# A change to a kernel

A Trainium2 kernel in raw Bass. Each change is traced through the code before it is run; then its result is given, and at the end why.

## The inputs

From the reference program:

~~~python
D_MODEL = 1024
BATCH = 1
SEQ = 1024
DEPTH = 2
HEAD_DIM = 64
A_HEADS = D_MODEL // 4 // HEAD_DIM
A_WIDTH = A_HEADS * HEAD_DIM
B_HEADS = D_MODEL // 2 // (2 * HEAD_DIM)
B_QK = B_HEADS * 2 * HEAD_DIM
B_V = B_HEADS * 2 * HEAD_DIM
C_WIDTH = D_MODEL // 4
MIX_WIDTH = A_WIDTH + B_V + C_WIDTH
IN_COLS = 3 * A_WIDTH + 2 * B_QK + B_V + 3 * C_WIDTH
SPLITS = (A_WIDTH, 2 * A_WIDTH, 3 * A_WIDTH,
          3 * A_WIDTH + B_QK, 3 * A_WIDTH + 2 * B_QK, 3 * A_WIDTH + 2 * B_QK + B_V,
          3 * A_WIDTH + 2 * B_QK + B_V + C_WIDTH, 3 * A_WIDTH + 2 * B_QK + B_V + 2 * C_WIDTH)
DILATED_PATTERNS = ((128, 1), (512, 4), (2048, 16))
Q_BLOCK = 128
CONV_WIDTH = 3
D_FF = ((8 * D_MODEL // 3 + 127) // 128) * 128
ROPE_THETA = 500000.0
ROPE_FRACTION = 4
NORM_EPS = 1e-6
SUBLN_EPS = 1e-5
kernel_name = "hybrid_dilated_diffattn_shortconv_block"
_drawn_inputs = setup_inputs
def setup_inputs(seed: int = 0) -> dict:
    key = jax.random.key(seed)
    ks = jax.random.split(key, 16)
    def nrm(k, shape, scale):
        return jax.random.normal(k, shape, jnp.float32) * scale
    return {
        "x": nrm(ks[0], (BATCH, SEQ, D_MODEL), 1.0),
        "positions": jnp.tile(jnp.arange(SEQ, dtype=jnp.int32)[None, :], (BATCH, 1)),
        "norm_mix_g": 1.0 + nrm(ks[1], (DEPTH, D_MODEL), 0.05),
        "w_in": nrm(ks[2], (DEPTH, D_MODEL, IN_COLS), D_MODEL ** -0.5),
        "lambda_q1": nrm(ks[3], (DEPTH, HEAD_DIM), 0.1),
        "lambda_k1": nrm(ks[4], (DEPTH, HEAD_DIM), 0.1),
        "lambda_q2": nrm(ks[5], (DEPTH, HEAD_DIM), 0.1),
        "lambda_k2": nrm(ks[6], (DEPTH, HEAD_DIM), 0.1),
        "subln_g": 1.0 + nrm(ks[7], (DEPTH, 2 * HEAD_DIM), 0.05),
        "conv_mix_w": nrm(ks[8], (DEPTH, CONV_WIDTH, C_WIDTH), CONV_WIDTH ** -0.5),
        "w_out": nrm(ks[9], (DEPTH, MIX_WIDTH, D_MODEL), MIX_WIDTH ** -0.5),
        "norm_ffn_g": 1.0 + nrm(ks[10], (DEPTH, D_MODEL), 0.05),
        "w_up": nrm(ks[11], (DEPTH, D_MODEL, 2 * D_FF), D_MODEL ** -0.5),
        "conv_ffn_w": nrm(ks[12], (DEPTH, CONV_WIDTH, D_FF), CONV_WIDTH ** -0.5),
        "w_down": nrm(ks[13], (DEPTH, D_FF, D_MODEL), D_FF ** -0.5),
        "final_g": 1.0 + nrm(ks[14], (D_MODEL,), 0.05),
    }
def setup_inputs(seed=0):
    import zlib
    import numpy as np
    out = dict(_drawn_inputs(seed))
    spreads = {}
    factors = {}
    for name, (base, spread) in spreads.items():
        noise = np.random.default_rng([zlib.crc32(name.encode()), seed]).standard_normal(out[name].shape)
        drawn = base * np.exp(spread * noise) if base else spread * noise
        out[name] = __import__('jax').numpy.asarray(drawn.astype(out[name].dtype))
    for name, factor in factors.items():
        out[name] = (out[name] * factor).astype(out[name].dtype)
    return out
~~~

## The kernel

This version passes the check below. Parts that the changes do not touch are left out, as marked.

~~~python
import math
from contextlib import ExitStack
import numpy as np
import concourse.bass as bass
import concourse.mybir as mybir
P = 128
D_MODEL = 1024
SEQ = 1024
DEPTH = 2
HEAD_DIM = 64
A_UNITS = D_MODEL // 4 // P
B_UNITS = D_MODEL // 2 // P
# ... lines 13 to 15 left out
KT = D_MODEL // P
QB = SEQ // P
HALF = 512
# ... lines 19 to 28 left out
MIX_UNITS = A_UNITS + B_UNITS + C_UNITS
ATTENDING = A_UNITS + B_UNITS
LAYER_TILES = 4 * MIX_UNITS + 3 * F_TILES
TILES = DEPTH * LAYER_TILES
# ... lines 33 to 39 stand in the diff
         ("S1", "T1", 2))
PRODUCTS = len(STEADY)
MADE = [(x, k) for x in ("B11", "B21", "B22", "B12", "T3", "T2", "T4") for k in range(D_MODEL // 2 // P)]
# ... lines 43 to 54 left out
LAY = V_SUBLN_SCALED + 1
V_FFN_G, V_NEXT_G = LAY, LAY + KT
V_SUBLN = V_NEXT_G + KT
# ... lines 58 to 79 left out
FINAL = ATTENDING - 1
EARLY, OPENED = (0, 1, 2), (3, 4)
LATE = (5, 6, 7)
LATE_ORDER = ((5, 0), (6, 0), (7, 0), (7, 1), (6, 1), (5, 1))
NARROW = "narrow"
OUT_TILES = EARLY + OPENED + (NARROW,) + LATE + (LATE[0],)
OUT_ORDER = OPENED + EARLY + LATE
# ... lines 87 to 110 left out
    for layer in range(DEPTH):
# ... lines 112 to 146 left out
def build(nc, x_t, positions, stream, vectors, first_g, rope, identity, causal, dilation, out_t):
# ... lines 148 to 154 left out
    with ctx:
        def sbuf(name, shape, dtype=f32):
            return ctx.enter_context(nc.sbuf_tensor(name, shape, dtype))
        def sem(name):
            return ctx.enter_context(nc.semaphore(name))
        def shared(*tensors):
            with ExitStack() as scope:
                return [scope.enter_context(nc.sbuf_tensor(*tensor)) for tensor in tensors]
# ... lines 163 to 170 left out
        (x_hi, x_lo, prob, k_lo, v_cur, v_next, heads, rstd_all, cos_t, sin_t, dilated_mask, causal_mask) = shared(
            ("x_hi", [P, KT, SEQ], f32r), ("x_lo", [P, KT, SEQ], f32r), ("prob", [P, 2, 2, SEQ], f32),
            ("k_lo", [P, 2, SEQ], f32r), ("v_cur", [P, QB, P], f32), ("v_next", [P, SEQ], f32),
            ("heads", [P, QB, P], f32), ("rstd_all", [P, SEQ], f32), ("cos_t", [P, SEQ], f32),
            ("sin_t", [P, SEQ], f32), ("dilated_mask", [P, SEQ], f32), ("causal_mask", [P, SEQ], bf16))
# ... lines 176 to 183 left out
        eye, ones = sbuf("eye", [P, P]), sbuf("ones", [P, P])
        padded = sbuf("padded", [P, PAD + SEQ])
        vec = sbuf("vec", [P, DEPTH, NV])
# ... lines 187 to 193 left out
        ps = ctx.enter_context(nc.psum_tensor("ps", [P, 8, HALF], f32))
# ... lines 195 to 202 left out
        lam, lam_exp = heads[:, 6, 0:2 * DEPTH], heads[:, 7, 0:2 * DEPTH]
        place, angle, turns = (heads[:, n, :] for n in range(2, 5))
        sine, cosine = heads[:, 0, :], heads[:, 1, :]
        squares = ((q_next[:, :], k_next[:, :], v_next[:, :], v_cur[:, :, :].rearrange("p b d -> p (b d)"),
# ... lines 207 to 212 stand in the diff
        low, high = slice(0, HEAD_DIM), slice(HEAD_DIM, P)
        halves_of_t = (slice(0, HALF), slice(HALF, SEQ))
        def bank(b, n=1):
            return ps[:, b:b + n, :].rearrange("p b t -> p (b t)")
        PROJ, SCORE, TURNED, HEAD = 0, 2, 6, 7
        DOWN = SCORE + 2
# ... lines 219 to 224 stand in the diff
        OPEN_BANKS = {OPENED[0]: (PROJ, PROJ + 1), OPENED[1]: (SCORE, SCORE + 2)}
        def groups(i, dilated):
            return [(j, b, min(4, i + 1 - b)) for j in ((1, 0) if dilated else (0,)) for b in range(0, i + 1, 4)]
        def half_added(layer, m, t):
            return (layer + 1) * ADDS - (2 - t) * KT + m + 1
# ... lines 230 to 233 left out
        def gain_of(layer, column, m):
            return vec[:, layer, column + m:column + m + 1]
# ... lines 236 to 249 left out
        half_done, evac_done = sem("half_done"), sem("evac_done")
        down_done, add_done = sem("down_done"), sem("add_done")
        block_raw, block_hi, block_ready = sem("block_raw"), sem("block_hi"), sem("block_ready")
        product_done, first_kept, combined = sem("product_done"), sem("first_kept"), sem("combined")
        xn_ready, b_hi_ready, b_lo_ready = sem("xn_ready"), sem("b_hi_ready"), sem("b_lo_ready")
        t1_made, t1_lo_ready = sem("t1_made"), sem("t1_lo_ready")
        tables_saved, tables_back = sem("tables_saved"), sem("tables_back")
        squares_ready, pairs_ready = [sem(f"squares_ready{t}") for t in range(2)], sem("pairs_ready")
        partial_ready, sum_done = sem("partial_ready"), sem("sum_done")
        zeros_ready = sem("zeros_ready")
        diag_ready, spread_done, rstd_ready = sem("diag_ready"), sem("spread_done"), sem("rstd_ready")
        next_ready, hi_kept, cur_ready = sem("next_ready"), sem("hi_kept"), sem("cur_ready")
# ... lines 262 to 270 left out
        final_hi, final_lo = sem("final_hi"), sem("final_lo")
        penultimate_hi, penultimate_lo = sem("penultimate_hi"), sem("penultimate_lo")
        value_ready, hi_ready, mix_ready = sem("value_ready"), sem("hi_ready"), sem("mix_ready")
# ... lines 274 to 279 stand in the diff
            return w[:, at // 2, (at % 2) * HALF_TILE:(at % 2 + 1) * HALF_TILE]
        def made(layer, x, k):
# ... lines 282 to 286 left out
        def raw(x, k):
            return x_raw[x][:, k, :] if x in x_raw else bank(CHAIN[k])
        def raw_block(layer, n):
            at, first = 0, layer * (len(plan) // DEPTH) + ATTENTION_TILES
# ... lines 291 to 318 left out
        def _(sp):
            last_in = {}
            def load(n):
                layer, kind, which, s = plan[n]
                base, place = layer * LAYER_TILES, stages[s]
                if s in last_in:
                    sp.wait_ge(stage_free, last_in[s] + 1)
                last_in[s] = n
                if s >= W_SLOTS:
                    sp.wait_ge(top_done, 2 * (layer + 1) * ATTENDING * QB)
# ... lines 329 to 334 left out
                else:
                    columns = slice(which * P, (which + 1) * P)
                    rows = place.rearrange("p (u n) -> p u n", n=P)
                    first, some = base + out_rows_tile(0), MIX_UNITS - 1
# ... lines 339 to 343 left out
            def save_h(layer):
                for m in range(KT):
                    sp.wait_ge(add_done, half_added(layer - 1, m, 1))
                    sp.dma_start(saved_h[m * P:(m + 1) * P, :], h[:, m, :]).then_inc(h_saved[m], 16)
            def load_h(layer):
                for n, m in enumerate(MIX_ORDER + (FINAL,)):
                    if m in SPLIT_BY_POOL:
                        sp.wait_ge(mix_by_pool, layer * len(SPLIT_BY_POOL) + n + 1)
                    elif m == C1:
                        sp.wait_ge(mix_lo_done, layer + 1)
                    else:
                        sp.wait_ge(conv_done, (layer + 1) * C_UNITS)
                        sp.wait_ge(next_ready, 2 * (layer + 1) * ATTENDING)
                    rows = slice(m * P, (m + 1) * P)
                    sp.dma_start(h[:, m, :], (saved_h if layer else x_t)[rows, :]).then_inc(h_back[m], 16)
            def load_x(t, m):
                rows = x_t[m * P:(m + 2) * P, halves_of_t[t]].rearrange("(k p) t -> p k t", p=P)
                sp.dma_start(h[:, m:m + 2, halves_of_t[t]], rows).then_inc(x_in[t][m // 2], 16)
            def load_tables(layer):
                sp.wait_ge(product_done, layer * LAYER_PRODUCTS)
                for n, table in enumerate((cos_t, sin_t)):
                    sp.dma_start(table[:, :], saved_tables[n, :, :]).then_inc(tables_back, 16)
                sp.wait_ge(stage_free, layer * len(plan) // DEPTH)
                sp.dma_start(causal_mask[:, :], causal).then_inc(masks_in, 16)
                sp.dma_start(dilated_mask[:, :], dilation).then_inc(masks_in, 16)
            n = 0
            for layer in range(DEPTH):
# ... lines 371 to 386 left out
                if layer == 0:
                    sp.wait_ge(tables_in, 16 * 4)
                    for m, table in enumerate((cos_t, sin_t)):
                        sp.dma_start(saved_tables[m, :, :], table[:, :]).then_inc(tables_saved, 16)
                load_h(layer)
                for _ in range(len(OUT_TILES) - 2 + 3 * F_TILES):
                    load(n)
# ... lines 394 to 402 stand in the diff
        @block.gpsimd
        def _(pool):
            seen = Seen()
            tile, block_at = [0], [0]
            def split():
                layer, kind, _, s = plan[tile[0]]
                n = tile[0] - layer * (len(plan) // DEPTH)
                tile[0] += 1
                wide = slice(0, P * len(EARLY) if kind == NARROW else D_MODEL)
# ... lines 412 to 511 left out
            def down_weights():
                tiles = staged(), staged()
                pool.sem_inc(block_raw, 4)
                for part in range(2):
                    for tile_blocks in tiles:
                        rest_of_block(tile_blocks[part])
                pool.sem_inc(stage_free, 2)
            def add_squares(rows, parts, m, other):
                combine(rows[m][:, parts], rows[m][:, parts], rows[other][:, parts], ALU.add)
            def sum_ffn(layer):
                rows = squares[1]
                for t in range(2):
                    pool.wait_ge(squares_ready[t], KT * (2 * layer + 1) + SUMMED_FFN)
                for m, other in ((0, 1), (2, 3)):
                    add_squares(rows, slice(0, SEQ), m, other)
                split()
                for m, other in ((0, 2), (0, 4)):
# ... lines 529 to 540 stand in the diff
                    pool.wait_ge(conv_done, layer * C_UNITS + 1)
                else:
                    pool.wait_ge(mix_kept, 2 * (layer * PENULTIMATE + m + 1))
# ... lines 544 to 552 left out
            for layer in range(DEPTH):
# ... lines 554 to 567 left out
                for what, n in feed_forward():
                    if what == "down":
                        down_weights()
                    elif n:
                        weights(n == 1)
                    else:
# ... lines 574 to 579 stand in the diff
            tile, half, turned, block_at = [0], [0], [0], [0]
            held = {}
            def next_tile():
# ... lines 583 to 605 left out
            def project_half(n, t, b, between={}):
                s = ready(n)
                take_bank(b)
                for k in range(KT):
                    if k in between:
                        between[k]()
                    ended = three_pass(bank(b), s, slice(k * P, (k + 1) * P), x_hi[:, k, halves_of_t[t]],
                                       x_lo[:, k, halves_of_t[t]], k == 0, k == KT - 1)
                half_ends(b, ended)
            def out_rows(n, t, b, units, start, stop, between={}):
                s = slot_of(n)
                for u in units:
# ... lines 618 to 620 left out
                    ended = three_pass(bank(b), s, slice(u * P, (u + 1) * P), hi[:, halves_of_t[t]],
# ... lines 622 to 628 left out
            def product(x, b, fresh=None):
# ... lines 630 to 632 left out
                for k in range(KT // 2):
# ... lines 634 to 639 left out
                    ended = block_pass(bank(b), n, k, hi[:, k, :], lo[:, k, :], k == 0, k == KT // 2 - 1)
# ... lines 641 to 669 left out
            def down(layer, pair):
                blocks = [next_block() for _ in range(4)]
                for m in range(KT):
# ... lines 673 to 679 left out
                    else:
                        pe.wait_ge(add_done, layer * ADDS + pair * KT + m - 1)
                    for t in range(2):
                        for f in range(2):
                            ended = block_pass(bank(DOWN + 2 * (m % 2) + t), here[f], m % (KT // 2),
                                               mix_hi[f][:, halves_of_t[t]], mix_lo[f][:, halves_of_t[t]],
                                               f == 0, f == 1)
                    ended.then_inc(down_done, 1)
            def last_down(layer):
                blocks = [next_block() for _ in range(4)]
                def part(f, m, t, b):
                    return block_pass(bank(b), blocks[m // (KT // 2) * 2 + f], m % (KT // 2),
                                      mix_hi[f][:, halves_of_t[t]], mix_lo[f][:, halves_of_t[t]], f == 0, f == 1)
                pe.wait_ge(block_ready, blocks[3] + 1)
                pe.wait_ge(mix_ready, (layer + 1) * F_TILES - 1)
                pe.wait_ge(add_done, half_added(layer, 0, 0) - 1)
                for f in range(2):
                    if f:
                        pe.wait_ge(mix_ready, (layer + 1) * F_TILES)
                    for m, b in enumerate(ROW_BANKS):
                        if f == 0 and b in ADDED_UP:
                            pe.wait_ge(combined, PRODUCTS * ((layer + 1) * F_TILES - 1) + ADDED_UP[b])
                        ended = part(f, m, 0, b)
                        if f:
# ... lines 704 to 712 stand in the diff
                    else:
                        b = ROW_BANKS[m]
                    if last and m >= len(RING):
                        pe.wait_ge(add_done, half_added(layer, m - len(RING), 1))
                    else:
                        pe.wait_ge(add_done, half_added(layer, ROW_BANKS.index(b), 0))
# ... lines 719 to 730 stand in the diff
                pe.wait_ge(squares_ready[1], KT * (2 * layer + 2))
                rows = [squares[1][p] for p in (0, OUT_ORDER.index(LATE_ORDER[4][0]), OUT_ORDER.index(LATE_ORDER[5][0]))]
                for b in range(QB // 2):
                    for row in rows:
                        ended = pe.matmul(ps[:, NORM[1], b:b + 1], row[:, HALF + b * P:HALF + (b + 1) * P], ones[:, 0:1],
                                          start=row is rows[0], stop=row is rows[-1])
                ended.then_inc(sum_done, 1)
            def spread(t):
                pe.wait_ge(diag_ready, seen(diag_ready))
                pe.matmul(bank(NORM[t]), ones[:, :], diagonal[:, halves_of_t[t]], start=True, stop=True)\
                  .then_inc(spread_done, 1)
            def start_normed(order, fed=None):
                tiles = (next_tile(), next_tile())
                banks = (PROJ, SPARE)
                def heads_of_x(i, t):
                    s, b = ready(tiles[i]), banks[i] + t
                    take_bank(b)
                    if fed is not None:
                        pe.wait_ge(add_done, half_added(fed, ROW_BANKS.index(b), 1))
                    for k in order:
                        w = slice(k * P, (k + 1) * P)
# ... lines 752 to 757 left out
                def rests_of_x(i, t):
                    for k in order:
# ... lines 760 to 762 left out
                        ended = pe.matmul(bank(banks[i] + t), w_hi[:, slot_of(tiles[i]), w], x_lo[:, k, halves_of_t[t]],
# ... lines 764 to 786 left out
            def scores(g, i):
                keys, queries = (i + 1) * P, slice(i * P, (i + 1) * P)
                for j in (1, 0):
                    if g:
                        pe.wait_ge(top_done, 2 * (g - 1) + 2 - j)
                    for n in range(0, keys, HALF):
# ... lines 793 to 795 left out
                        ended = pe.matmul(out, q_split[:, j, queries], k_lo[:, j, n:n + wide], start=False, stop=True)
                    ended.then_inc(score_done, 1)
            def turn_group(g, i, dilated, layer, u, n):
# ... lines 799 to 805 left out
                for b in range(blocks):
                    ended = pe.transpose(ps[:, TURNED, b * P:(b + 1) * P], prob[:, g % 2, j, (b0 + b) * P:(b0 + b + 1) * P],
# ... lines 808 to 810 left out
            def attend_group(g, i, dilated, layer, u, n):
# ... lines 812 to 817 left out
                for b in range(b0, b0 + blocks):
                    ended = pe.matmul(ps[:, HEAD, at:at + wide], turned_groups[count % 2][:, (b - b0) * P:(b - b0 + 1) * P],
                                      v_cur[:, b, dims], start=b == 0, stop=b == i)
                return ended
            def turn_v():
                for b in range(QB):
                    ended = pe.transpose(ps[:, IDLE[b // 4], (b % 4) * P:(b % 4 + 1) * P],
                                         v_next[:, b * P:(b + 1) * P], eye[:, :])
                ended.then_inc(v_turned, 1)
            def turn_heads(layer, u):
# ... lines 828 to 831 left out
                for b in range(QB):
                    ended = pe.transpose(ps[:, IDLE[b // 4], (b % 4) * P:(b % 4 + 1) * P],
                                         heads_of(u)[:, b, :], eye[:, :])
                ended.then_inc(heads_turned, 1)
            def attention(layer):
# ... lines 837 to 846 left out
                for u in range(ATTENDING):
                    dilated = u < A_UNITS
                    for i in range(QB):
# ... lines 850 to 904 left out
                        for m in range(len(todo)):
                            if m + 1 < len(todo):
                                turn_group(g, i, dilated, layer, u, m + 1)
                            ended = attend_group(g, i, dilated, layer, u, m)
                        ended.then_inc(head_done, 1)
            def out_projection(layer):
# ... lines 911 to 935 left out
                between = {(7, 1): {4: lambda: sum_squares(0)}, (6, 1): {2: lambda: spread(0)}}
# ... lines 937 to 940 left out
                for i, (m, t) in enumerate(LATE_ORDER):
# ... lines 942 to 946 left out
            pe.matmul(ps[:, HEAD, 0:2 * DEPTH], ones[:, :], lam[:, :], start=True, stop=True).then_inc(lam_summed, 1)
            for layer in range(DEPTH):
# ... lines 949 to 951 left out
                for what, n in feed_forward():
# ... lines 953 to 956 left out
                            first_products(layer)
                    elif n < PAIRS - 1:
# ... lines 959 to 966 stand in the diff
            turned, block_at = [0], [0]
            def head_tile(m, t, by):
                act.activation(x_hi[:, m, halves_of_t[t]], h[:, m, halves_of_t[t]], ACT.Copy, scale=by)\
                   .then_inc(x_hi_ready, 1)
            def square_tile(out, m, t):
                act.activation(out, h[:, m, halves_of_t[t]], ACT.Square).then_inc(squares_ready[t], 1)
            def keep_rstd(norm, t):
                act.wait_ge(spread_done, 2 * norm + t + 1)
                act.activation(rstd_all[:, halves_of_t[t]], bank(NORM[t]), ACT.Copy).then_inc(rstd_ready, 1)
            def prepare_loaded():
                for t in range(2):
                    for m in range(KT):
                        act.wait_ge(x_in[t][m // 2], 16)
                        head_tile(m, t, gain[:, m:m + 1])
                    for m in range(KT):
                        square_tile(squares[0][m][:, halves_of_t[t]], m, t)
            def keep_first_product(layer, f):
# ... lines 984 to 986 left out
                out = q_next[:, 0:HALF] if f else padded[:, PAD:PAD + HALF]
                act.activation(out, bank(STEADY[0][2]), ACT.Copy).then_inc(first_kept, 1)
            def prepare_ffn(layer):
# ... lines 990 to 994 left out
                def square_late(n):
# ... lines 996 to 998 left out
                    square_tile(squares[1][p][:, halves_of_t[t]] if p < KT - 1 else bank(LAST_SQUARES[t]), m, t)
                def round_rows(x):
                    for k in range(KT // 2):
# ... lines 1002 to 1005 left out
                        act.activation(x_blocks[x][0][:, k, :], raw(x, k), ACT.Copy).then_inc(b_hi_ready, 1)
# ... lines 1007 to 1014 left out
                    round_rows(x)
            def prepare_next(layer):
# ... lines 1017 to 1029 stand in the diff
                act.activation(turned_groups[turned[0] % 2][:, 0:size], ps[:, TURNED, 0:size], ACT.Copy)\
                   .then_inc(turned_out, 1)
                turned[0] += 1
            def keep_v():
                act.wait_ge(v_turned, seen(v_turned))
                flat = v_cur[:, :, :].rearrange("p b d -> p (b d)")
                for t in range(2):
                    act.activation(flat[:, halves_of_t[t]], bank(IDLE[t]), ACT.Copy).then_inc(v_kept, 1)
            def keep_mix(layer, u):
                act.wait_ge(heads_turned, seen(heads_turned))
                by = 1.0 if u < A_UNITS else gain_of(layer, V_SUBLN_SCALED, 0)
                if u >= PENULTIMATE:
                    for t in range(2):
                        act.activation(x_hi[:, u, halves_of_t[t]], bank(IDLE[t]), ACT.Copy, scale=by)\
                           .then_inc(final_hi if u == FINAL else penultimate_hi, 1)
                else:
                    if layer:
                        act.wait_ge(h_saved[u], 16 * layer)
                    for t in range(2):
                        act.activation(h[:, u, halves_of_t[t]], bank(IDLE[t]), ACT.Copy, scale=by)\
                           .then_inc(mix_kept, 1)
            def keep_first(layer):
                part = halves_of_t[0]
                act.wait_ge(first_rotated, 2 * layer + 1)
                act.activation(q_split[low, 0, part], q_next[low, part], ACT.Copy).then_inc(first_hi_kept, 1)
                act.activation(q_split[high, 1, part], q_next[high, part], ACT.Copy).then_inc(first_hi_kept, 1)
                act.wait_ge(first_rotated, 2 * layer + 2)
                act.activation(k_twice[high, 0, part], k_next[low, part], ACT.Copy).then_inc(first_hi_kept, 1)
                act.activation(k_twice[low, 1, part], k_next[high, part], ACT.Copy).then_inc(first_hi_kept, 1)
            def keep_q(attended, part=slice(0, SEQ)):
# ... lines 1060 to 1062 left out
                act.activation(q_split[low, 0, part], q_next[low, part], ACT.Copy).then_inc(hi_kept, 1)
                act.activation(q_split[high, 1, part], q_next[high, part], ACT.Copy).then_inc(hi_kept, 1)
            def cross_k(attended, part=slice(0, SEQ)):
                act.wait_ge(next_ready, 2 * attended + 2)
                act.activation(k_twice[high, 0, part], k_next[low, part], ACT.Copy).then_inc(hi_kept, 1)
                act.activation(k_twice[low, 1, part], k_next[high, part], ACT.Copy).then_inc(hi_kept, 1)
# ... lines 1069 to 1074 left out
            def keep_head(g, i, u):
# ... lines 1076 to 1078 left out
                if dilated:
                    for j in range(2):
                        act.activation(heads[:, i, HEAD_DIM * j:HEAD_DIM * (j + 1)],
                                       ps[:, HEAD, HEAD_DIM * j:HEAD_DIM * (j + 1)], ACT.Copy,
                                       scale=share[:, g % 2, j:j + 1]).then_inc(head_out, 1)
                else:
                    act.activation(heads[:, i, :], ps[:, HEAD, 0:P], ACT.Copy, scale=share[:, g % 2, 0:1])\
                       .then_inc(head_out, 1)
                    act.activation(ps[:, HEAD, P:2 * P], ps[:, HEAD, 0:P], ACT.Square,
                                   scale=share[:, g % 2, 0:1], accum_out=head_sums[:, u // FINAL, i:i + 1]).then_inc(head_out, 1)
# ... lines 1089 to 1179 left out
            act.activation(lam_exp[:, :], ps[:, HEAD, 0:2 * DEPTH], ACT.Exp).then_inc(lam_exped, 1)
            act.wait_ge(tables_free, 1)
            for head in (0, HEAD_DIM):
                for table, source in ((sin_t, sine), (cos_t, cosine)):
                    act.dma_start(table[head:head + ROPE_DIMS, :], source).then_inc(tables_in, 16)
            for layer in range(DEPTH):
                keep_rstd(2 * layer, 0)
                keep_rstd(2 * layer, 1)
# ... lines 1188 to 1190 left out
                for what, n in feed_forward():
                    if what == "up":
                        hidden(layer, n, ahead == "up")
                    elif n < PAIRS - 1:
                        down(layer, n)
                    else:
# ... lines 1197 to 1203 stand in the diff
            half, adds, sums = [0], [0], [0]
            def evacuate(t, out, b):
                dve.wait_ge(half_done, half[0] + 1)
                dve.tensor_tensor(out[:, halves_of_t[t]], bank(b), rstd_all[:, halves_of_t[t]], ALU.mult)\
                   .then_inc(evac_done, 1)
                half[0] += 1
            def add_out(layer, m, t, b):
                dve.wait_ge(h_back[m], 16 * (layer + 1))
                dve.wait_ge(half_done, half[0] + 1)
                dve.tensor_tensor(h[:, m, halves_of_t[t]], bank(b), h[:, m, halves_of_t[t]], ALU.add)\
                   .then_inc(evac_done, 1)
                half[0] += 1
            def absorb(t, order, g_of):
                for m in order:
                    dve.wait_ge(x_hi_ready, seen(x_hi_ready))
                    dve.scalar_tensor_tensor(x_lo[:, m, halves_of_t[t]], h[:, m, halves_of_t[t]], g_of(m),
                                             x_hi[:, m, halves_of_t[t]].bitcast(f32),
                                             ALU.mult, ALU.subtract).then_inc(x_lo_ready, 1)
            def add_down(m):
                dve.wait_ge(down_done, adds[0] + 1)
                dve.tensor_tensor(h[:, m, :], bank(DOWN + 2 * (m % 2), 2), h[:, m, :], ALU.add)\
                   .then_inc(add_done, 1)
                adds[0] += 1
            def add_half(t, m, b):
                dve.wait_ge(down_done, adds[0] + 1)
                dve.tensor_tensor(h[:, m, halves_of_t[t]], bank(b), h[:, m, halves_of_t[t]], ALU.add)\
                   .then_inc(add_done, 1)
                adds[0] += 1
            def rsqrt(sums, width, eps, room):
                mean, t, y = room
                dve.tensor_scalar(mean, sums, 1.0 / width, eps, ALU.mult, ALU.add).then_inc(dve_seq, 1)
# ... lines 1235 to 1238 left out
                dve.tensor_scalar(y.bitcast(i32), y.bitcast(i32), -1.0, float(0x5F3759DF), ALU.mult, ALU.add)\
                   .then_inc(dve_seq, 1)
                dve.wait_ge(dve_seq, seen(dve_seq))
                for _ in range(3):
                    dve.scalar_tensor_tensor(t, y, -0.5, mean, ALU.mult, ALU.mult).then_inc(dve_seq, 1)
                    dve.wait_ge(dve_seq, seen(dve_seq))
                    dve.tensor_tensor(t, t, y, ALU.mult).then_inc(dve_seq, 1)
                    dve.wait_ge(dve_seq, seen(dve_seq))
                    dve.scalar_tensor_tensor(y, t, 1.5, y, ALU.add, ALU.mult).then_inc(dve_seq, 1)
                    dve.wait_ge(dve_seq, seen(dve_seq))
                return y
# ... lines 1250 to 1256 stand in the diff
                    added = dve.tensor_tensor(rows[0][:, part], other, rows[0][:, part], ALU.add)
                    if m < KT - 1:
                        added.then_inc(dve_seq, 1)
                        dve.wait_ge(dve_seq, seen(dve_seq))
                added.then_inc(partial_ready, 1)
            def roots(t):
                dve.wait_ge(sum_done, seen(sum_done))
                n = QB // 2
                room = (rs[:, 0, 0:n], rs[:, 1, 0:n], ps[:, NORM[t], P:P + n])
                y = rsqrt(ps[:, NORM[t], 0:n], D_MODEL, NORM_EPS, room)
                blocks = [P, QB // 2, P]
                dve.tensor_tensor(diagonal[:, halves_of_t[t]].rearrange("p (b q) -> p b q", q=P),
                                  eye[:, :].unsqueeze(1).broadcast_to(blocks), y.unsqueeze(2).broadcast_to(blocks),
                                  ALU.mult).then_inc(diag_ready, 1)
            def rotate(x, part=slice(0, SEQ), done=next_ready):
                swap = [p ^ (ROPE_DIMS // 2) for p in range(32)]
                dve.wait_ge(evac_done, half[0])
                dve.stream_shuffle(shuffled[:, part], x[:, part], swap).then_inc(dve_seq, 1)
                dve.wait_ge(dve_seq, seen(dve_seq))
                dve.tensor_tensor(shuffled[:, part], shuffled[:, part], sin_t[:, part], ALU.mult).then_inc(dve_seq, 1)
                dve.tensor_tensor(x[:, part], x[:, part], cos_t[:, part], ALU.mult).then_inc(dve_seq, 1)
                dve.wait_ge(dve_seq, seen(dve_seq, 2))
                dve.tensor_tensor(x[:, part], x[:, part], shuffled[:, part], ALU.add).then_inc(done, 1)
            def keep_k(attended, part=slice(0, SEQ), rotated=None):
# ... lines 1281 to 1286 left out
                dve.tensor_copy(k_twice[low, 0, part], k_next[low, part]).then_inc(dve_seq, 1)
                dve.tensor_copy(k_twice[high, 1, part], k_next[high, part]).then_inc(dve_seq, 1)
# ... lines 1289 to 1473 left out
            def first_blocks(layer):
                norm, rows = 2 * layer + 1, range(KT // 2)
# ... lines 1476 to 1572 left out
            def convolve_gates(layer, f):
# ... lines 1574 to 1577 left out
                for back in (1, 2):
                    tap = gain_of(layer, V_CONV_FFN + TAPS * f, TAPS - 1 - back)
                    dve.scalar_tensor_tensor(k_next[:, :], padded[:, PAD - back:PAD - back + SEQ], tap,
                                             k_next[:, :], ALU.mult, ALU.add).then_inc(dve_seq, 1)
                    dve.wait_ge(dve_seq, seen(dve_seq))
            def value():
                dve.wait_ge(silu_done, seen(silu_done))
                dve.wait_ge(combined, sums[0])
                dve.tensor_tensor(k_next[:, :], k_next[:, :], q_next[:, :], ALU.mult).then_inc(dve_seq, 1)
# ... lines 1587 to 1608 left out
            def next_norm(layer):
                dve.wait_ge(add_done, adds[0])
                for t in range(2):
                    for m, b in enumerate(ROW_BANKS):
                        add_half(t, m, b)
                    absorb(t, range(KT), lambda m: gain_of(layer, V_NEXT_G, m))
                partial(2 * layer + 2, 0, 1)
                roots(0)
# ... lines 1617 to 1647 stand in the diff
                dve.wait_ge(dve_seq, seen(dve_seq))
                dve.tensor_scalar(angle, angle, turn_by[:, 0:1], None, ALU.mult).then_inc(dve_seq, 1)
                dve.wait_ge(dve_seq, seen(dve_seq))
                dve.tensor_scalar(turns, angle, 1 / TWO_PI, None, ALU.mult).then_inc(dve_seq, 1)
# ... lines 1652 to 1656 left out
                for part in (TURN_A, TURN_B, TURN_C):
                    dve.scalar_tensor_tensor(angle, turns, -part, angle, ALU.mult, ALU.add).then_inc(dve_seq, 1)
# ... lines 1659 to 1661 left out
                dve.tensor_scalar(turns, angle, -1.0, None, ALU.mult).then_inc(dve_seq, 1)
# ... lines 1663 to 1667 left out
                dve.tensor_scalar(turns, angle, turn_by[:, 1:2], None, ALU.mult).then_inc(dve_seq, 1)
                dve.wait_ge(dve_seq, seen(dve_seq))
                dve.sem_inc(angle_ready, 1)
            def lambdas():
                dve.wait_ge(lam_exped, seen(lam_exped))
                for layer in range(DEPTH):
# ... lines 1674 to 1680 left out
                    dve.tensor_tensor(vec[:, layer, V_SUBLN_SCALED:V_SUBLN_SCALED + 1],
                                      vec[:, layer, V_SUBLN:V_SUBLN + 1],
                                      vec[:, layer, V_ONE_LESS:V_ONE_LESS + 1], ALU.mult).then_inc(dve_seq, 1)
                    dve.wait_ge(dve_seq, seen(dve_seq))
            dve.memset(ones[:, :], 1.0).then_inc(dve_seq, 1)
# ... lines 1686 to 1688 left out
            dve.memset(sin_t[:, :], 0.0).then_inc(dve_seq, 1)
            dve.wait_ge(dve_seq, seen(dve_seq))
            dve.memset(cos_t[:, :], 1.0).then_inc(dve_seq, 1)
# ... lines 1692 to 1729 left out
    for layer in range(DEPTH):
# ... lines 1731 to 1757 left out
    for layer in range(DEPTH):
# ... lines 1759 to 1791 left out
~~~

## The check

Each version is built for the chip and then run in the instruction-level simulator with its race detector on. The run must end, and the outputs must be finite and agree with the reference within bounds. A version can fail by a data race, a semaphore race, a deadlock, NaN or inf, wrong values, a read of memory that it has not written, or a refusal by the build. The simulator fills memory that was never written with NaN and refuses most reads of bytes that still belong to an earlier tile.

## Change 1, to the kernel above

~~~diff
--- before.py
+++ after.py
@@ -33,7 +33,8 @@
 W_SLOTS = 2
 PAIRS = F_TILES // 2
 ADDS = (PAIRS - 1) * KT + 2 * KT
-SUMMED_FFN, SUMMED = 5, 6
+SUMMED_FFN, SUMMED = 5, 7
+ROWS_BY_POOL = ((5, 6, 7), (2, 5))
 STEADY = (("A11", "B11", 0), ("A22", "T4", 1), ("S1", "T1", 2), ("S2", "T2", 3), ("S3", "T3", 0), ("A12", "B21", 3),
           ("S4", "B22", 2))
 FIRST = (("A11", "B11", 0), ("A12", "B21", 1), ("S4", "B22", 2), ("S3", "T3", 3), ("S2", "T2", 0), ("A22", "T4", 1),
@@ -207,6 +208,8 @@
                     padded[:, PAD:], prob[:, 0, 1, :], prob[:, 1, 0, :], prob[:, 1, 1, :]),
                    (q_next[:, :], k_next[:, :], heads[:, :, :].rearrange("p b d -> p (b d)"), rstd_all[:, :],
                     x_squares[:, :], more_x_squares[:, :], padded[:, PAD:]))
+        last_rstd = rstd_all
+        scaled = [[prob[:, 0, 0, 0:HALF], prob[:, 0, 0, HALF:], cos_t[:, 0:HALF]], [sin_t[:, 0:HALF], sin_t[:, HALF:]]]
         final_heads = v_next[:, :].rearrange("p (b d) -> p b d", d=P)
         diagonal = squares[0][0]
         turned_groups = (padded[:, PAD:PAD + HALF], padded[:, PAD + HALF:])
@@ -219,6 +222,7 @@
         SPARE = SCORE + 2
         IDLE = (SCORE + 1, SCORE + 3)
         ROW_BANKS, RING = (4, 5, 6, 7, 0, 1, 3, 2), (4, 5, 0, 1)
+        UNREAD = 6
         NORM, THIRD, LAST_SQUARES = (SCORE, SCORE + 1), (TURNED, HEAD), (TURNED, HEAD)
         CHAIN = (4, 5, 6, 7)
         ADDED_UP = {0: 3, 1: 4, 3: 6, 2: 7}
@@ -274,6 +278,7 @@
         gate_ready, gate_used = sem("gate_ready"), sem("gate_used")
         conv_ready, silu_done = sem("conv_ready"), sem("silu_done")
         out_ready, out_done = sem("out_ready"), sem("out_done")
+        scaled_ready, out_by_pool = sem("scaled_ready"), sem("out_by_pool")
         block = ctx.enter_context(nc.Block())
         def block_of(w, n):
             at = (n % blocks_of_layer + 2) % W_BLOCKS
@@ -394,9 +399,15 @@
                     n += 1
                 if layer == 0:
                     sp.wait_ge(tables_saved, 32)
-            for t in range(2):
-                for m in range(KT):
-                    sp.wait_ge(out_ready, KT * t + m + 1)
+            by_dve, by_pool = 0, 0
+            for t, order in enumerate(((0, 1, 2, 5, 6, 7, 3, 4), (0, 1, 2, 3, 4, 5, 6, 7))):
+                for m in order:
+                    if m in ROWS_BY_POOL[t]:
+                        by_pool += 1
+                        sp.wait_ge(out_by_pool, by_pool)
+                    else:
+                        by_dve += 1
+                        sp.wait_ge(out_ready, by_dve)
                     sp.dma_start(out_t[m * P:(m + 1) * P, halves_of_t[t]], h[:, m, halves_of_t[t]])\
                       .then_inc(out_done, 16)
             sp.wait_ge(out_done, 2 * 16 * KT)
@@ -529,12 +540,20 @@
                     add_squares(rows, slice(0, SEQ), m, other)
                 pool.sem_inc(pairs_ready, 1)
             def sum_last(t):
-                for m in range(0, SUMMED, 2):
+                for m in range(0, SUMMED - 1, 2):
                     pool.wait_ge(squares_ready[t], KT * 2 * DEPTH + m + 2)
                     add_squares(squares[0], halves_of_t[t], m, m + 1)
                     if m:
                         add_squares(squares[0], halves_of_t[t], 0, m)
+                pool.wait_ge(squares_ready[t], KT * 2 * DEPTH + SUMMED)
+                add_squares(squares[0], halves_of_t[t], 0, SUMMED - 1)
                 pool.sem_inc(pairs_ready, 1)
+            def last_rows(t):
+                pool.wait_ge(rstd_ready, 2 * DEPTH + t + 1)
+                for n, m in enumerate(ROWS_BY_POOL[t]):
+                    pool.wait_ge(scaled_ready, t * len(ROWS_BY_POOL[0]) + n + 1)
+                    pool.tensor_tensor(h[:, m, halves_of_t[t]], scaled[t][n], last_rstd[:, halves_of_t[t]], ALU.mult)\
+                        .then_inc(out_by_pool, 1)
             def split_mix(layer, m):
                 hi, lo = mixed[m]
                 if m == C0:
@@ -574,6 +593,8 @@
                         first_weights(layer)
             for t in range(2):
                 sum_last(t)
+            for t in range(2):
+                last_rows(t)
         @block.tensor
         def _(pe):
             seen = Seen()
@@ -704,9 +725,9 @@
                             ended.then_inc(down_done, 1)
                 last = layer == DEPTH - 1
                 for m in range(KT):
-                    if last and m == 2:
-                        sum_squares(0)
-                    if last and m == 5:
+                    if last and m == 4:
+                        sum_end(0)
+                    if last and m == 7:
                         spread(0)
                     if last:
                         b = RING[m % len(RING)]
@@ -719,12 +740,26 @@
                     for f in range(2):
                         ended = part(f, m, 1, b)
                     ended.then_inc(down_done, 1)
+                if last:
+                    sum_end(1)
+                    for m in range(4):
+                        part(0, m, 1, UNREAD)
+                    spread(1)
             def sum_squares(t):
                 pe.wait_ge(partial_ready, seen(partial_ready))
                 for b in range(QB // 2):
                     block_of_t = slice(t * HALF + b * P, t * HALF + (b + 1) * P)
                     ended = pe.matmul(ps[:, NORM[t], b:b + 1], squares[0][0][:, block_of_t], ones[:, 0:1],
                                       start=True, stop=True)
+                ended.then_inc(sum_done, 1)
+            def sum_end(t):
+                pe.wait_ge(pairs_ready, DEPTH + t + 1)
+                pe.wait_ge(squares_ready[t], KT * (2 * DEPTH + 1))
+                for b in range(QB // 2):
+                    block_of_t = slice(t * HALF + b * P, t * HALF + (b + 1) * P)
+                    for m in (0, SUMMED):
+                        ended = pe.matmul(ps[:, NORM[t], b:b + 1], squares[0][m][:, block_of_t], ones[:, 0:1],
+                                          start=m == 0, stop=m == SUMMED)
                 ended.then_inc(sum_done, 1)
             def sum_last_rows(layer):
                 pe.wait_ge(partial_ready, seen(partial_ready))
@@ -959,8 +994,6 @@
                         down(layer, n)
                     else:
                         last_down(layer)
-            sum_squares(1)
-            spread(1)
         @block.scalar
         def _(act):
             seen = Seen()
@@ -1017,13 +1050,21 @@
                 for t in range(2):
                     for m in range(KT):
                         act.wait_ge(add_done, half_added(layer, m, t))
-                        if layer < DEPTH - 1:
-                            head_tile(m, t, gain_of(layer, V_NEXT_G, m))
-                        else:
-                            square_tile(squares[0][m][:, halves_of_t[t]], m, t)
-                    if layer < DEPTH - 1:
-                        for m in range(KT):
-                            square_tile(squares[0][m][:, halves_of_t[t]], m, t)
+                        head_tile(m, t, gain_of(layer, V_NEXT_G, m))
+                    for m in range(KT):
+                        square_tile(squares[0][m][:, halves_of_t[t]], m, t)
+            def prepare_last():
+                layer = DEPTH - 1
+                for t in range(2):
+                    for m in range(KT):
+                        act.wait_ge(add_done, half_added(layer, m, t))
+                        square_tile(squares[0][m][:, halves_of_t[t]], m, t)
+                        if t and m == KT - 2:
+                            keep_rstd(2 * DEPTH, 0)
+                    for n, m in enumerate(ROWS_BY_POOL[t]):
+                        act.activation(scaled[t][n], h[:, m, halves_of_t[t]], ACT.Copy,
+                                       scale=gain_of(layer, V_NEXT_G, m)).then_inc(scaled_ready, 1)
+                keep_rstd(2 * DEPTH, 1)
             def keep_turned(g, i, dilated, n):
                 size = groups(i, dilated)[n][2] * P
                 act.wait_ge(turned_done, turned[0] + 1)
@@ -1197,7 +1238,9 @@
                         silu()
                         keep_value(F_TILES - 1)
                     ahead = what
-                prepare_next(layer)
+                if layer < DEPTH - 1:
+                    prepare_next(layer)
+            prepare_last()
         @block.vector
         def _(dve):
             seen = Seen()
@@ -1250,7 +1293,7 @@
             def partial(norm, t, first):
                 part, rows = halves_of_t[t], squares[norm % 2]
                 if first > 1:
-                    dve.wait_ge(pairs_ready, {1: 1, 3: 2, 4: 3 + t}[norm])
+                    dve.wait_ge(pairs_ready, {1: 1, 3: 2}[norm])
                 for m in range(first, KT):
                     dve.wait_ge(squares_ready[t], KT * norm + m + 1)
                     other = rows[m][:, part] if m < len(rows) else bank(LAST_SQUARES[t])
@@ -1617,31 +1660,29 @@
                 partial(2 * layer + 2, 1, 1)
                 dve.wait_ge(rstd_ready, seen(rstd_ready))
             def last_norm():
-                def out(t, rows):
-                    for m in rows:
+                rows = [[m for m in range(KT) if m not in ROWS_BY_POOL[t]] for t in range(2)]
+                def out(t, some):
+                    for m in some:
                         dve.scalar_tensor_tensor(h[:, m, halves_of_t[t]], h[:, m, halves_of_t[t]],
                                                  gain_of(DEPTH - 1, V_NEXT_G, m), bank(NORM[t]),
                                                  ALU.mult, ALU.mult).then_inc(out_ready, 1)
-                def add_ends(rows):
-                    for m in rows:
+                def add_ends(some):
+                    for m in some:
                         add_half(1, m, RING[m % len(RING)])
                 dve.wait_ge(add_done, adds[0])
                 for m, b in enumerate(ROW_BANKS):
                     add_half(0, m, b)
-                partial(2 * DEPTH, 0, SUMMED)
-                add_ends((0, 1))
+                add_ends((0, 1, 2, 3))
                 roots(0)
-                add_ends((2, 3, 4, 5))
+                add_ends((4, 5, 6))
                 dve.wait_ge(spread_done, 2 * 2 * DEPTH + 1)
-                out(0, (0, 1))
-                add_ends((6,))
-                out(0, (2, 3))
+                out(0, rows[0][:1])
                 add_ends((7,))
-                out(0, (4, 5, 6, 7))
-                partial(2 * DEPTH, 1, SUMMED)
+                out(0, rows[0][1:3])
                 roots(1)
+                out(0, rows[0][3:])
                 dve.wait_ge(spread_done, 2 * 2 * DEPTH + 2)
-                out(1, range(KT))
+                out(1, rows[1])
             def angles():
                 dve.wait_ge(pos_in, 32)
                 dve.tensor_copy(angle, place.bitcast(i32)).then_inc(dve_seq, 1)
~~~

### Trace

1. Hunks in order.
- Constants: SUMMED goes from 6 to 7; ROWS_BY_POOL = ((5,6,7),(2,5)) is new.
- Buffers: `last_rstd` names rstd_all; `scaled` takes prob[:,0,0,:], cos_t's first half and sin_t. UNREAD is bank 6.
- Semaphores: scaled_ready and out_by_pool.
- SP: the output DMAs wait on two counters, in a new row order.
- Pool: `sum_last` adds row 6; `last_rows` multiplies into h.
- PE: `sum_end` replaces `sum_squares` for norm 4 (banks 2 and 3); sum and spread move to m = 4 and 7; four `part` calls go into bank 6.
- ACT: `prepare_last` does squares, scaled rows and two `keep_rstd`.
- DVE: the `partial` calls of `last_norm` go, and its outputs are split around `roots(1)`.

2. Does `sum_last` still cover rows 0 to 6? The loop runs m = 0, 2, 4. It waits for squares_ready[t] at 34, 36 and 38 and adds 1 into 0; 3 into 2 and 2 into 0; 5 into 4 and 4 into 0. Then comes a wait for 32+7 = 39 and row 6 into 0. Row 7 is left for PE, which takes `for m in (0, SUMMED)`. All eight squares are summed once. How `combine` waits inside is in left-out lines; the old chain had the same form of calls ahead of `pool.sem_inc(pairs_ready, 1)`.

3. Thresholds of `sum_end`. pairs_ready gets one per `sum_ffn`, so 2, then 3 and 4; the waits are DEPTH+t+1 = 3 and 4. squares_ready[t] gets 8 per norm, and the wait is 8*5 = 40, the total after norm 4. Both waits need the last increment. Each column has start on row 0 and stop on row 7. A later column's start clears the bank's bits, but the earlier columns are already complete, and the Trainium skill's PSUM page says only bits are cleared, not data.

4. Are banks 2 and 3 free at that time? ROW_BANKS puts m=7 in bank 2 and m=6 in bank 3 for t=0. The squares wait of 40 on half 0 follows add_done for all eight t=0 rows, so DVE has read both. RING uses 4, 5, 0, 1. Bank 6 held m=2 of t=0, read by `add_half(0, 2, 6)` long before the dummy matmuls, which follow `sum_end(1)`. Nothing printed reads bank 6 afterwards.

5. Deadlock question around `roots(0)`. DVE does t=0 adds, then t=1 adds 0 to 3. PE issues m=0..3, then `sum_end(0)`, needing only ACT squares and Pool sums of half 0. DVE `roots(0)` gets sum_done and raises diag_ready, then adds 4, 5, 6. PE m=4..6 wait on adds 0..2; `spread(0)` waits diag_ready; m=7 waits add 3. DVE then waits spread_done 9, writes row 0, adds 7. ACT squares t=1 rows 0..6, waits spread_done 9, squares row 7. `sum_end(1)` then has 40 and pairs 4; DVE reaches `roots(1)` after rows 1 and 2; `spread(1)` follows the dummies. No cycle.

6. rstd_ready: `last_rows` waits 2*DEPTH+t+1 = 5 and 6. The printed ACT loop calls `keep_rstd(2*layer, 0)` and `(2*layer, 1)`, giving 4 over two layers. Would the feed-forward norm add more? The body of `prepare_ffn` and parts of other ACT helpers are left out. If it added 4, the waits would be stale. squares[1] contains rstd_all, and xn_ready suggests that norm is applied when the blocks are made, which fits a count of 4. On the printed calls 5 and 6 are exact.

7. scaled_ready: ACT raises 3, then 2. Pool waits 1, 2, 3, then 3+1 = 4 and 5. Each is written before it is read, and ACT has read h row m before Pool overwrites it. Row m's square was issued before too, and the ACT increment comes after it; ACT is strict FIFO. Pool operands are SBUF only: scaled, rstd_all, h. Legal.

8. SP counters. t=0 order 0,1,2,5,6,7,3,4: DVE rows 0,1,2 are counts 1..3, Pool rows 5,6,7 counts 1..3, rows 3,4 counts 4,5. DVE emits `rows[0][:1]`, `[1:3]`, `[3:]` = 0; 1,2; 3,4. t=1: rows 0,1,3,4,6,7 are 6..11, and Pool rows 2,5 are 4,5. The counts match and 16 DMAs reach 256.

9. Do DVE outputs race with ACT reads of h? `out(0, ...)` follows spread_done 9, which follows squares 40. ACT's scaled reads touch only Pool's rows. Half 1 is the same with spread_done 10. The diagonal's half t overwrites squares[0][0] only after sum_done.

10. Who else holds the scaled bytes? prob[:,0,0,:] is not in squares[0]. ACT writes scaled[0] after the last t=0 add while PE still reads mix_hi and mix_lo for t=1; scaled[1] may be written during the dummies. Whether mix_hi or mix_lo lie in prob, cos_t or sin_t is in left-out lines. cos_t and sin_t serve something else in the feed-forward, since `load_tables` waits for product_done, and products precede `last_down` on PE. rstd_all's first half is written after the t=0 downs; its second half after `spread(1)`, the last PE work. No conflict is visible.

11. PSUM bank sharing. `keep_rstd(2 * DEPTH, 0)` waits spread_done 9 and reads bank 2 on ACT; DVE `out(0, ...)` waits for the same 9 and reads bank 2. Nothing orders them; bank 3 is alike at 10. The Trainium skill's PSUM page says two engines reading one bank and quadrant collide on the chip, reads included. The check is the simulator's race detector, however, and two reads leave no conflicting value. Whether it counts this as a bank conflict is not shown. This is the main open risk.

12. Removed waits: `partial` for norm 4 carried pairs_ready and squares_ready; `sum_end` now carries both. partial_ready loses its norm-4 increments together with its norm-4 waits. The `partial` map drops key 4, which is no longer called.

13. Weighing: counters, banks and row coverage close. The riskiest new access is the ACT read of the NORM banks beside DVE's; the spread_done waits order both behind PE's write. Next come the hidden placement of the mix tensors and rstd_ready's count. The forecast is a pass, with a data race as the likeliest failure.

Verdict before the run: it passes the check (chance of passing: 73 in 100).

### Result

The version failed with a data race.

~~~text
PsumBankConflict: PSUM bank conflict (core 0): Activation READ(ps) and the earlier DVE READ(ps) both use PSUM bank 2, partitions 0-31, and nothing orders them: the earlier instruction is DVE instruction #2128 and engine Activation is only synchronized with DVE instructions through #2127.
Prior Instruction I-24768 : DVE TensorScalarPtr wait:S[spread_done]>=9 out=[dt.float32@h_set:[[8192, 128], [1, 512]]] in=[dt.float32@h_set:[[8192, 128], [1, 512]], dt.float32@vec_set+179:[[194, 128], [1, 1]], dt.float32@ps_set+1024:[[4096, 128], [1, 512]]] op0=AluOpType.mult reverse0=False op1=AluOpType.mult reverse1=False apply_transpose=False is_tensor_scalar_addr=False is_scalar_tensor_tensor=True is_tensor_tensor_scan=False negate_second_output=False  update:S[out_ready]++1
Current Instruction I-20128 : ACT Activation wait:S[spread_done]>=9 out=[dt.float32@rstd_all_set:[[1024, 128], [1, 512]]] in=[dt.float32@ps_set+1024:[[4096, 128], [1, 512]], 0, 1, 0] func=ActivationFunctionType.Copy  update:S[rstd_ready]++1
~~~

## Why change 1 failed

Another version passed the same check. Against the failing version:

~~~diff
--- before.py
+++ after.py
@@ -222,7 +222,7 @@
         SPARE = SCORE + 2
         IDLE = (SCORE + 1, SCORE + 3)
         ROW_BANKS, RING = (4, 5, 6, 7, 0, 1, 3, 2), (4, 5, 0, 1)
-        UNREAD = 6
+        UNREAD, SPREAD_AGAIN = 6, 7
         NORM, THIRD, LAST_SQUARES = (SCORE, SCORE + 1), (TURNED, HEAD), (TURNED, HEAD)
         CHAIN = (4, 5, 6, 7)
         ADDED_UP = {0: 3, 1: 4, 3: 6, 2: 7}
@@ -257,6 +257,7 @@
         product_done, first_kept, combined = sem("product_done"), sem("first_kept"), sem("combined")
         xn_ready, b_hi_ready, b_lo_ready = sem("xn_ready"), sem("b_hi_ready"), sem("b_lo_ready")
         t1_made, t1_lo_ready = sem("t1_made"), sem("t1_lo_ready")
+        spread_again = sem("spread_again")
         tables_saved, tables_back = sem("tables_saved"), sem("tables_back")
         squares_ready, pairs_ready = [sem(f"squares_ready{t}") for t in range(2)], sem("pairs_ready")
         partial_ready, sum_done = sem("partial_ready"), sem("sum_done")
@@ -742,9 +743,12 @@
                     ended.then_inc(down_done, 1)
                 if last:
                     sum_end(1)
-                    for m in range(4):
-                        part(0, m, 1, UNREAD)
+                    for m in range(2):
+                        for f in range(2):
+                            part(f, m, 1, UNREAD)
                     spread(1)
+                    pe.matmul(bank(SPREAD_AGAIN), ones[:, :], diagonal[:, HALF:], start=True, stop=True)\
+                      .then_inc(spread_again, 1)
             def sum_squares(t):
                 pe.wait_ge(partial_ready, seen(partial_ready))
                 for b in range(QB // 2):
@@ -1064,7 +1068,8 @@
                     for n, m in enumerate(ROWS_BY_POOL[t]):
                         act.activation(scaled[t][n], h[:, m, halves_of_t[t]], ACT.Copy,
                                        scale=gain_of(layer, V_NEXT_G, m)).then_inc(scaled_ready, 1)
-                keep_rstd(2 * DEPTH, 1)
+                act.wait_ge(spread_again, 1)
+                act.activation(last_rstd[:, HALF:], bank(SPREAD_AGAIN), ACT.Copy).then_inc(rstd_ready, 1)
             def keep_turned(g, i, dilated, n):
                 size = groups(i, dilated)[n][2] * P
                 act.wait_ge(turned_done, turned[0] + 1)
@@ -1675,7 +1680,7 @@
                 add_ends((0, 1, 2, 3))
                 roots(0)
                 add_ends((4, 5, 6))
-                dve.wait_ge(spread_done, 2 * 2 * DEPTH + 1)
+                dve.wait_ge(rstd_ready, 2 * DEPTH + 1)
                 out(0, rows[0][:1])
                 add_ends((7,))
                 out(0, rows[0][1:3])
~~~

Two engines read PSUM bank 2 with nothing ordering one read against the other. The added `keep_rstd(2 * DEPTH, 0)` in `prepare_last` waits `spread_done` at 2\*4+0+1 = 9 and copies `bank(NORM[0])`, bank 2, into `rstd_all`. DVE's `dve.wait_ge(spread_done, 2 * 2 * DEPTH + 1)`, also 9, releases `out(0, rows[0][:1])`, which reads the same bank. Both waits sit behind PE's `spread(0)`, neither behind the other. The message names this pair: `TensorScalarPtr` with `update:S[out_ready]++1`, and the ACT copy with `update:S[rstd_ready]++1`.

The repair replaces DVE's wait with `dve.wait_ge(rstd_ready, 2 * DEPTH + 1)`, so all DVE reads of spread 0 follow ACT's copy. Half 1 had the same gap at 10 on bank 3. There the repair writes the spread twice: ACT copies `bank(SPREAD_AGAIN)`, bank 7, after `spread_again`, while DVE reads bank 3. Both cure the conflict by order or by separate banks.

The deciding rule is in the message and on the Trainium skill's PSUM page: two engines on one bank and quadrant collide, reads against reads included. That page measured ScalarE-read with VectorE-read raising the error, with readers mostly getting wrong data, so a chip would be harmed whenever the two reads overlap. This kernel on a chip was not run.

The trace in hindsight. Step 11 found the exact pair: "Nothing orders them; bank 3 is alike at 10." It then set the finding aside because "two reads leave no conflicting value", assuming that the race detector judges only by values. The check's printed list names a data race without saying whether a PSUM bank conflict counts as one; the result shows that it does, read against read included. The PSUM page cited in that step already made the pair a fault on the chip, so the version should not have been forecast to pass on the ground that the values agree. Missing order, with equal thresholds of 9 and no DVE wait on `rstd_ready` in `last_norm`, was enough.

Step 13 repeated the slip. "The spread_done waits order both behind PE's write" is true, but says nothing about ACT against DVE.

Before the change the same DVE wait and reads were safe because ACT made no norm-4 copy: `out` was then the only reader of the last spread. The half-1 pair that step 11 names is a second instance. The passing version does not have it, since ACT reads bank 7 there.

To carry over. When a change adds a ScalarE read of a PSUM bank that VectorE also reads, check that a semaphore orders the two reads against each other; equal waits on the producing matmul's semaphore do not, and read against read still collides.
